# A change to a kernel

A Trainium2 kernel in raw Bass. Each change is traced through the code before it is run; then its result is given, and at the end why.

## The inputs

From the reference program:

~~~python
D_MODEL = 1024
BATCH = 1
SEQ = 1024
DEPTH = 1
MEM_LEN = 256
MLA_HEADS = 8
QK_NOPE_DIM = 64
QK_ROPE_DIM = 32
V_HEAD_DIM = 64
Q_LORA_RANK = 384
KV_LORA_RANK = 256
MLA_OUT = MLA_HEADS * V_HEAD_DIM
CONV_GROUPS = 8
CONV_DIM = 512
CONV_WIDTH = 3
GROUP_DIM = 64
MIX_WIDTH = MLA_OUT + CONV_DIM
IN_PROJ_COLS = Q_LORA_RANK + KV_LORA_RANK + QK_ROPE_DIM + 3 * CONV_DIM
ROPE_THETA = 10000.0
Q_BLOCK = 128
X_HEADS = 4
X_HEAD_DIM = D_MODEL // X_HEADS
PEER_HEADS = 8
PEER_KEYS = 128
PEER_EXPERTS = PEER_KEYS * PEER_KEYS
PEER_QDIM = 128
PEER_TOPK = 16
PEER_BLOCK = 128
EPS = 1e-6
kernel_name = 'hybrid_mla_shortconv_memxattn_peer'
_drawn_inputs = setup_inputs
def setup_inputs(seed: int = 0) -> dict:
    key = jax.random.key(seed)
    ks = iter(jax.random.split(key, 32))
    f32 = jnp.float32
    def nrm(shape, scale):
        return jax.random.normal(next(ks), shape, f32) * scale
    def gain(shape):
        return 1.0 + 0.02 * jax.random.normal(next(ks), shape, f32)
    L = DEPTH
    x = jax.random.normal(next(ks), (BATCH, SEQ, D_MODEL), f32)
    mem = jax.random.normal(next(ks), (BATCH, MEM_LEN, D_MODEL), f32)
    offs = jax.random.randint(next(ks), (BATCH, 1), 0, 1024, dtype=jnp.int32)
    positions = offs + jnp.arange(SEQ, dtype=jnp.int32)[None, :]
    return {
        'x': x,
        'mem': mem,
        'positions': positions,
        'g_mix': gain((L, D_MODEL)),
        'w_in': nrm((L, D_MODEL, IN_PROJ_COLS), D_MODEL ** -0.5),
        'g_q': gain((L, Q_LORA_RANK)),
        'w_uq': nrm((L, Q_LORA_RANK, MLA_HEADS * (QK_NOPE_DIM + QK_ROPE_DIM)), Q_LORA_RANK ** -0.5),
        'g_kv': gain((L, KV_LORA_RANK)),
        'w_ukv': nrm((L, KV_LORA_RANK, MLA_HEADS * (QK_NOPE_DIM + V_HEAD_DIM)), KV_LORA_RANK ** -0.5),
        'conv_w': nrm((L, CONV_WIDTH, CONV_DIM), CONV_WIDTH ** -0.5),
        'g_out': gain((L, MIX_WIDTH)),
        'w_o': nrm((L, MIX_WIDTH, D_MODEL), MIX_WIDTH ** -0.5),
        'g_x': gain((L, D_MODEL)),
        'g_mem': gain((L, D_MODEL)),
        'w_xq': nrm((L, D_MODEL, D_MODEL), D_MODEL ** -0.5),
        'w_xkv': nrm((L, D_MODEL, 2 * D_MODEL), D_MODEL ** -0.5),
        'w_xo': nrm((L, D_MODEL, D_MODEL), D_MODEL ** -0.5),
        'g_ffn': gain((L, D_MODEL)),
        'w_pq': nrm((L, D_MODEL, PEER_HEADS * PEER_QDIM), D_MODEL ** -0.5),
        'sub_keys': nrm((L, PEER_HEADS, 2, PEER_KEYS, PEER_QDIM // 2), (PEER_QDIM // 2) ** -0.5),
        'u_experts': nrm((L, PEER_EXPERTS, D_MODEL), D_MODEL ** -0.5),
        'v_experts': nrm((L, PEER_EXPERTS, D_MODEL), PEER_HEADS ** -0.5),
        'g_final': gain((D_MODEL,)),
    }
def setup_inputs(seed=0):
    import zlib
    import numpy as np
    out = dict(_drawn_inputs(seed))
    spreads = {}
    factors = {'g_q': 3.173, 'g_out': 2.716, 'g_x': 8.0, 'g_mem': 8.0, 'g_ffn': 22.886, 'g_final': 7.96}
    for name, (base, spread) in spreads.items():
        noise = np.random.default_rng([zlib.crc32(name.encode()), seed]).standard_normal(out[name].shape)
        drawn = base * np.exp(spread * noise) if base else spread * noise
        out[name] = __import__('jax').numpy.asarray(drawn.astype(out[name].dtype))
    for name, factor in factors.items():
        out[name] = (out[name] * factor).astype(out[name].dtype)
    return out
~~~

## The kernel

This version passes the check below. Parts that the changes do not touch are left out, as marked.

~~~python
import math
from contextlib import ExitStack
import concourse.bass as bass
from concourse import mybir
F32 = mybir.dt.float32
BF16 = mybir.dt.bfloat16
U32 = mybir.dt.uint32
I32 = mybir.dt.int32
ALU = mybir.AluOpType
ACT = mybir.ActivationFunctionType
AX_X = mybir.AxisListType.X
P = 128
SEQ = 1024
D = 1024
KT = D // P
BLOCKS = SEQ // P
MEM = 256
HEADS = 8
NOPE, ROPE, VDIM = 64, 32, 64
HALF = ROPE // 2
QK = NOPE + ROPE
QRANK, KVRANK = 384, 256
QT, KVT = QRANK // P, KVRANK // P
# ... lines 24 to 27 left out
XHEADS, XDIM = 4, 256
PHEADS, PKEYS, PDIM = 8, 128, 64
# ... lines 30 to 37 left out
HALFC = 512
HB = 2
NG = BLOCKS // HB
GT = HB * P
HH = HB * HEADS
WRING = 4
HSLOTS = 3
WCHUNK = 2048
RING = 6
RECTS = [(0, 1, 16), (1, 1, 8), (2, 2, 5), (4, 4, 3), (8, 8, 1)]
CAND = sum(ni * nj for _, ni, nj in RECTS)
# ... lines 49 to 54 stand in the diff
LEAD = 16
PARTS = [(0, 0, 1), (0, 1, 1), (0, 2, 2), (0, 4, 4)] + [(b, hd, HHALF) for b in range(1, BLOCKS) for hd in (0, HHALF)]
PART_AT = {(b * EXPERTS + hd * TOPK) // 2: n for n, (b, hd, _) in enumerate(PARTS)}
# ... lines 58 to 65 stand in the diff
          ("ox", 2 * HB), ("cb", 2 * HB),
          ("nT", 1), ("pq", 4), ("ps", 2 * HB)]
HALVED = ("head", "wo", "pT", "cb", "nT", "pq", "ps")
def halved_pairs():
    pairs, unit = set(), FIRST_UNITS
    for g in range(1, NG):
        for stage, jobs in STAGES:
# ... lines 73 to 78 left out
def units_before_keys(g):
    units = FIRST_UNITS
# ... lines 81 to 110 left out
C_CQ, C_CKVR, C_CONV, C_UQ, C_UKV, C_HEAD, C_O, C_XQ, C_XK, C_XV, C_XO, C_PQ, C_KEYS = 0, 2, 4, 10, 12, 13, 16, 20, 24, 25, 26, 30, 32
# ... lines 112 to 116 left out
LATE_XQ = 6
# ... lines 118 to 122 left out
    before = sum(LATE_AT_TURN[:turn])
    return [f for f, end in enumerate(LATE_ENDS) if before < end <= before + LATE_AT_TURN[turn]]
assert len(LATE_AT_TURN) == HH + 4 and LATE_ENDS[-2] == sum(LATE_AT_TURN)
def bank_jobs():
    jobs = [("m", "mT", i, "D") for i in range(4)]
    for part in range(KEY_PARTS):
# ... lines 129 to 131 left out
    for g in range(NG):
# ... lines 133 to 142 left out
        add("hx", 2, "D")
        add("gb", 2, "D")
        for b in range(HB + 1):
            if b < HB:
                some("q", (2 * b, 2 * b + 1), "A")
                some("kv", (2 * b, 2 * b + 1), "A")
                some("gss", (b,), "A")
            if b:
                some("qT", (2 * b - 2, 2 * b - 1), "A")
                some("kT", (2 * b - 2, 2 * b - 1), "A")
# ... lines 153 to 160 stand in the diff
            continue
        add("wo", 2 * HB, "D")
        add("hT", 2 * HB, "D")
        add("xq", 2 * HB, "A")
        add("xs", 2 * HB, "A")
        add("pT", 2 * HB, "A")
        add("ox", 2 * HB, "A")
        add("cb", 2 * HB, "D")
        add("nT", 2 * HB, "A")
# ... lines 170 to 223 left out
def layer_kernel(nc, w, out):
    ctx = ExitStack()
    with ctx:
        def at(name, kb, shape, dt=F32):
            size = math.prod(shape[1:]) * (2 if dt == BF16 else 4)
            assert FIRST_BYTE + int(kb * KB) + size <= LAST_BYTE, name
            return nc.alloc_sbuf_tensor_at(name, shape, dt, offset=FIRST_BYTE + int(kb * KB))
        def sem(name):
            return ctx.enter_context(nc.semaphore(name))
# ... lines 233 to 256 left out
        eps = own("eps", [P, 3])
        ss = own("ss", [P, 16])
        std = own("std", [P, 24])
# ... lines 260 to 306 left out
        choice = scores_s[:].rearrange("p b s n -> p b (s n)")
# ... lines 308 to 310 left out
        T = own("T", [P, KT, GT])
# ... lines 312 to 314 left out
        T2 = own("T2", [P, KT, GT])
# ... lines 316 to 320 left out
        xs = at("xs", s0, [P, HB, D])
# ... lines 322 to 327 left out
        lat = at("lat", s0 + 20, [P, LT, GT])
        rtmp = at("rtmp", s0 + 25, [P, 2, 2 * HEADS, HALF])
        krs = at("krs", s0 + 27, [P, HB, ROPE])
        probT = at("probT", s0 + 20, [P, 2, SEQ])
        kT_n = at("kT_n", s0 + 28, [QK, HEADS, GT])
        sq = at("sq", s0 + 28, [P, LT, GT])
# ... lines 334 to 340 stand in the diff
        ang = at("ang", r0 + 32, [P, 4, BLOCKS, HALF])
        mask_f = at("mask_f", r0 + 39, [P, P])
        xqs = at("xqs", r0, [P, 4, WCHUNK])
        values_0 = at("values_0", r0 + 32, [P, 3, WCHUNK])
        xkT = at("xkT", r0 + 56, [P, KT, MEM])
        xo_0 = at("xo_0", s0, [P, WCHUNK])
        xo_1 = at("xo_1", s0 + 28, [P, WCHUNK])
        xo_2b = at("xo_2b", s0 + 24, [P, D])
        posf = at("posf", r0 + 36, [P, BLOCKS])
        invf = at("invf", r0 + 37, [P, HALF])
        posi = at("posi", r0 + 38, [P, BLOCKS], I32)
        ps = ctx.enter_context(nc.psum_tensor("ps", [P, 8, HALFC], F32))
# ... lines 353 to 370 left out
        late_set = sem("late_set")
# ... lines 372 to 377 left out
        bank_set = sem("bank_set")
        act_out = sem("act_out")
# ... lines 380 to 384 left out
        xk_stored = sem("xk_stored")
# ... lines 386 to 413 left out
        rows_in = [sem(f"rows_in{s}") for s in range(RR)]
# ... lines 415 to 425 left out
        def bank(part, stage, i):
            return ps[:, JOB[part, stage, i] % RING, :]
        def filled(eng, part, stage, i):
            eng.wait_ge(bank_set, JOB[part, stage, i] + 1)
        def emptied(eng, part, stage, i):
            n = JOB[part, stage, i]
            eng.wait_ge(act_out if EMPTIER[n] == "A" else dve_out, COUNT[n])
        def chunk_no(g, c):
            return g * CHUNKS + c
        def chunk(no):
            return wbuf[:, no % WRING, :]
# ... lines 437 to 443 left out
        def chunk_in(eng, no):
            eng.wait_ge(w_in[no % WRING], CHUNK_IN[no])
# ... lines 446 to 455 left out
        def tokens(b):
            return slice(b * P, (b + 1) * P)
# ... lines 458 to 464 left out
        def take(gen, n=1):
            for _ in range(n):
                if gen is not None:
                    next(gen, None)
# ... lines 469 to 472 left out
        def _(sp):
# ... lines 474 to 514 left out
            def front(g):
# ... lines 516 to 549 left out
                if g == 0:
                    sp.wait_ge(late_set, 2)
# ... lines 552 to 559 left out
                if g == 0:
                    sp.wait_ge(keys_stored, 16)
                    for c, first, second in ((0, xo_0[:, 0:D], xo_0[:, D:]), (1, xo_1[:, 0:D], xo_1[:, D:]),
                                             (2, xo_2a[:], xo_2b[:]), (3, xo_3[:, 0:D], xo_3[:, D:])):
                        for hh, dst in enumerate((first, second)):
                            sp.dma_start(dst.rearrange("p (t c) -> p t c", t=2), output_weights(c, hh)).then_inc(xo_in[c], 16)
# ... lines 566 to 573 left out
                if g == 1:
                    sp.wait_ge(xk_stored, 16)
# ... lines 576 to 608 left out
        def _(pool):
# ... lines 610 to 630 left out
            made(pool.tensor_copy(mask[:], mask_f[:]))
            for a, n, step, base in ((0, 3, 0, 0), (1, 1, 0, 16), (2, 2, 5, 24), (4, 4, 3, 34), (8, 8, 1, 46)):
                made(pool.iota(ints[:, a:a + n], pattern=[[step, n]], base=base, channel_multiplier=0))
            made(pool.tensor_copy(starts[:], ints[:]))
            assert done[0] == POOL_CONSTS, done[0]
            for n in range(BLOCKS * EXPERTS):
                b, k = n // EXPERTS, n % EXPERTS
# ... lines 638 to 650 stand in the diff
                    pool.wait_ge(ax_set, ADDED_BEFORE[m + 1])
                pool.indirect_dma_start(out=rows[n % RR][:], out_offset=None, in_=w["experts"][:, :],
                                        in_offset=bass.IndirectOffsetOnAxis(ap=idx[:, b % 2, k:k + 1], axis=0))\
                    .then_inc(rows_in[n % RR], 16)
        @block.scalar
        def _(act):
            def root(dst, src, width, times=1.0, bias=0):
                return act.activation(dst, src, ACT.Sqrt, bias=eps[:, bias:bias + 1], scale=times / width)
            def keep_h(b):
# ... lines 660 to 662 left out
                act.copy(acc_v[:, b % 2, :], h[:, b % HB, :]).then_inc(h_set, 1)
            def exp_gates(part):
                act.wait_ge(gate_in, part + 1)
                act.activation(part_gates(part), part_gates(part), ACT.Exp).then_inc(gate_exp, 1)
            def row_work():
                for p in range(PAIRS + 5):
# ... lines 669 to 671 left out
                    if at_pair == 2 and b:
# ... lines 673 to 678 left out
                        root(fstd[:, (b - 1) % 2:(b - 1) % 2 + 1], fss[:, (b - 1) % 2:(b - 1) % 2 + 1], D).then_inc(froot_set, 1)
# ... lines 680 to 709 left out
            def memory_keys():
                for part in range(KEY_PARTS):
                    filled(act, "m", "kv", 2 * part)
                    act.copy(xkT[:, 4 * part:4 * part + 2, :], bank("m", "kv", 2 * part).rearrange("p (k m) -> p k m", k=2))\
                        .then_inc(act_out, 1)
            def late_out(f):
                act.wait_ge(late_set, f + 1)
                if f < LATE_XW:
                    act.copy(xv[:, f % 2, half_cols(f // 2)], late_bank(f)).then_inc(late_act, 1)
                else:
                    act.copy(T2[:, 0:4, tokens(1)], late_bank(f).rearrange("p (m t) -> p m t", m=4)).then_inc(late_act, 1)
            def enter(g, work=None, units=0):
# ... lines 722 to 727 left out
                root(std[:, 0:HB], ss[:, 0:HB], D).then_inc(root_set, 1)
            def front(g, work):
# ... lines 730 to 735 left out
                for i, (first, n) in enumerate(LATENTS):
# ... lines 737 to 743 left out
                    ins.then_inc(act_out, 1)
                take(work, ROOMS[g]["kr"])
                filled(act, g, "kr", 0)
                act.copy(krs[:].rearrange("p b r -> p (b r)"), bank(g, "kr", 0)[:, 0:HB * ROPE]).then_inc(act_out, 1)
                for i in range(2):
                    take(work, ROOMS[g]["gc"])
                    filled(act, g, "gc", i)
                    act.copy(gcb[:, 2 * i:2 * i + 2, :].rearrange("p m t -> p (m t)"), bank(g, "gc", i)).then_inc(act_out, 1)
# ... lines 752 to 754 left out
                root(std[:, 4 + HB:4 + 2 * HB], both[:, HB:2 * HB], KVRANK).then_inc(act_out, 1)
# ... lines 756 to 761 left out
                for b in range(HB + 1):
                    if b < HB:
                        tile = qk[b % 2]
                        for s in range(2):
                            take(work, ROOMS[g]["q"])
                            filled(act, g, "q", 2 * b + s)
                            act.activation(tile[:, 4 * s:4 * s + 4, :],
                                           bank(g, "q", 2 * b + s)[:, 0:QRANK].rearrange("p (h d) -> p h d", h=4),
                                           ACT.Copy, scale=rinv[:, 4 + b:5 + b]).then_inc(act_out, 1)
                        for s in range(2):
# ... lines 772 to 776 left out
                            act.activation(vals_n[:, 4 * s:4 * s + 4, b, :], kv[:, :, NOPE:], ACT.Copy,
                                           scale=rinv[:, 4 + HB + b:5 + HB + b]).then_inc(act_out, 1)
                        filled(act, g, "gss", b)
                        root(gsq[:, 2 * b:2 * b + 2, :].rearrange("p m t -> p (m t)"), bank(g, "gss", b), GDIM).then_inc(act_out, 1)
                    if b == 1 and g:
                        act.drain()
                        act.copy(h[:], xs[:]).then_inc(stream_set, 1)
                        act.drain()
                    if b:
                        take(work, ROOMS[g]["qT"])
                        for s in range(2):
                            i = 2 * (b - 1) + s
                            filled(act, g, "qT", i)
                            act.copy(qT[:, 4 * s:4 * s + 4, tokens(b - 1)],
                                     bank(g, "qT", i)[0:QK, :].rearrange("p (h t) -> p h t", h=4)).then_inc(act_out, 1)
                        for s in range(2):
                            i = 2 * (b - 1) + s
                            filled(act, g, "kT", i)
                            act.copy(kT_n[:, 4 * s:4 * s + 4, tokens(b - 1)],
                                     bank(g, "kT", i)[0:QK, :].rearrange("p (h t) -> p h t", h=4)).then_inc(act_out, 1)
# ... lines 797 to 802 left out
                def turned(i, part):
# ... lines 804 to 810 left out
                    act.copy(probT[:, i % 2, first:first + m], ps[:, 4, 0:m]).then_inc(pt_set, 1)
# ... lines 812 to 836 left out
                def squares(stage, b, col):
                    if (g, stage, b) == (0, "wo", 1):
                        act.wait_ge(late_dve, LATE_WO // 2 + 2)
# ... lines 840 to 843 left out
                def turned_out(stage, i, tile):
                    filled(act, g, stage, i)
                    act.copy(tile[:, 4 * (i % 2):4 * (i % 2) + 4, tokens(i // 2)],
                             bank(g, stage, i).rearrange("p (k t) -> p k t", k=4)).then_inc(act_out, 1)
                def cross_exps(i, before):
# ... lines 849 to 856 left out
                    ins.then_inc(act_out, 1)
                def features_out(stage, i):
                    filled(act, g, stage, i)
                    act.copy(T2[:, 2 * i:2 * i + 2, :].rearrange("p m t -> p (m t)"), bank(g, stage, i)).then_inc(act_out, 1)
                def block_out(stage, b, j):
                    filled(act, g, stage, 2 * b + j)
                    act.copy(T2[:, 4 * j:4 * j + 4, tokens(b)], bank(g, stage, 2 * b + j).rearrange("p (m t) -> p m t", m=4))\
                        .then_inc(act_out, 1)
                def scores_out(b, j):
# ... lines 866 to 880 stand in the diff
                        block_out("xqb", 0, j)
                    for n, i in enumerate((0, 2)):
                        cross_exps(i, n)
                    for i in range(2):
# ... lines 885 to 904 stand in the diff
                    block_squares("cb", 1, 8, 16, 1.0, 0)
                    for i in range(2, 4):
                        turned_out("nT", i, T)
                    take(work, 3)
                    block_queries_out(1)
                    act.wait_ge(xv_stored, 16)
# ... lines 911 to 923 left out
                root(std[:, 12:12 + HB], ss[:, 4:4 + HB], D, XDIM, 2).then_inc(root_set, 1)
# ... lines 925 to 942 left out
                root(std[:, 16:16 + HB], ss[:, 8:8 + HB], D).then_inc(root_set, 1)
# ... lines 944 to 957 left out
            for m in range(2):
# ... lines 959 to 962 left out
                root(std[:, 20 + m:21 + m], ss[:, 12 + m:13 + m], D).then_inc(mem_root, 1)
# ... lines 964 to 974 left out
        def _(pe):
            def open_bank(part, stage, i):
                n = JOB[part, stage, i]
                if n >= RING:
                    pe.wait_ge(act_out if EMPTIER[n - RING] == "A" else dve_out, COUNT[n - RING])
                return ps[:, n % RING, :]
            def turn(part, stage, i, src, tiles=4, rows=P):
                dst = open_bank(part, stage, i)
                for k in range(tiles):
                    tr = pe.transpose(dst[0:rows, k * P:(k + 1) * P], src(k), ident[:])
                tr.then_inc(bank_set, 1)
            def row_work():
                for n in range(-2, 2 * PAIRS):
                    if n >= 0 and OWNED[n]:
# ... lines 989 to 991 left out
                        if n == 0:
                            pe.wait_ge(late_act, LATE_WO // 2 + 1)
                            pe.wait_ge(late_dve, LATE_WO // 2 + 2)
                        pe.wait_ge(diag_set, m + 1)
                        for half in range(2):
                            mm = pe.matmul(ps[:, 6 + half, :], diag[:, m % DIAGS, :], rows[n % RR][:, D + half * HALFC:D + (half + 1) * HALFC],
                                           start=(k == 0), stop=(k == EXPERTS - 2))
                        mm.then_inc(mm_set, 1)
                    yield
            def units(work, n):
                take(work, 2 * n)
# ... lines 1003 to 1007 left out
            def project(g, stage, i, c, src, b, step):
                dst = open_bank(g, stage, i)
                for q in range(2):
# ... lines 1011 to 1014 left out
                    for k in range(4):
                        mm = pe.matmul(dst, src[:, 4 * q + k, tokens(b)],
# ... lines 1017 to 1021 left out
            def features(g, stage, i, cols, step):
                dst = open_bank(g, stage, i)
                for m, (c, col, width) in enumerate(cols):
                    for q in range(2):
# ... lines 1026 to 1030 left out
                        for k in range(4):
                            mm = pe.matmul(dst[:, m * GT:(m + 1) * GT],
# ... lines 1033 to 1040 left out
            def memory_keys():
                for part in range(KEY_PARTS):
# ... lines 1043 to 1047 left out
                    for i in range(2):
                        dst = open_bank("m", "kv", 2 * part + i)
                        for ct in (2 * i, 2 * i + 1):
                            for k in range(KT):
                                first = k % 4 * HALFC + ct * P
                                mm = pe.matmul(dst[:, ct % 2 * MEM:(ct % 2 + 1) * MEM], xqs[:, 2 * part + k // 4, first:first + P],
                                               memT[:, k, :], start=(k == 0), stop=(k == KT - 1))
                        mm.then_inc(bank_set, 1)
            def late_work():
                for f in range(LATE_XW):
# ... lines 1058 to 1063 left out
                    for k in range(KT):
                        mm = pe.matmul(late_bank(f), memT[:, k, m * P:(m + 1) * P],
# ... lines 1066 to 1074 left out
                for half in range(2):
                    for q in range(2):
                        c = C_O + 2 * half + q
                        chunk_in(pe, chunk_no(0, c))
                        for k in range(4):
                            mm = pe.matmul(late_bank(LATE_WO + half), T2[:, 4 * q + k, tokens(1)],
# ... lines 1081 to 1087 left out
                for m in range(4):
                    for q in range(2):
                        for k in range(4):
                            mm = pe.matmul(late_bank(LATE_XQ)[:, m * P:(m + 1) * P], xqs[:, q, k * HALFC + m * P:k * HALFC + (m + 1) * P],
# ... lines 1092 to 1095 left out
            def front(g, work):
# ... lines 1097 to 1116 left out
                dst = open_bank(g, "ss", 0)
                pe.wait_ge(sq_set, (g + 1) * 3)
                for b in range(HB):
                    for k in range(LT):
                        col = b if k < QT else HB + b
                        mm = pe.matmul(dst[:, col:col + 1], sq[:, k, tokens(b)], ones[:, 0:1],
# ... lines 1123 to 1128 left out
                for b in range(HB + 1):
                    if b < HB:
                        for s in range(2):
                            dst = open_bank(g, "q", 2 * b + s)
                            chunk_in(pe, chunk_no(g, C_UQ + s))
                            for k in range(QT):
                                mm = pe.matmul(dst[:, 0:QRANK], lat[:, k, tokens(b)],
# ... lines 1136 to 1140 left out
                        for s in range(2):
                            dst = open_bank(g, "kv", 2 * b + s)
                            for k in range(KVT):
                                first = k * D + s * HALFC
                                mm = pe.matmul(dst, lat[:, QT + k, tokens(b)],
# ... lines 1146 to 1149 left out
                        dst = open_bank(g, "gss", b)
# ... lines 1151 to 1163 left out
                def score(i):
                    b, hd = i % HB, i // HB
                    n = key_blocks(g, i) * P
                    dst = head_scores(i, n)
# ... lines 1168 to 1191 left out
                def weigh(i):
# ... lines 1193 to 1199 left out
                    for k in range(blocks):
                        v = head_vals(g, hd)[:, k * VDIM:(k + 1) * VDIM] if k < g * HB else vals_n[:, hd, k - g * HB, :]
                        mm = pe.matmul(ps[:, 5, i % 8 * VDIM:(i % 8 + 1) * VDIM], probT[:, i % 2, k * P:(k + 1) * P], v,
                                       start=(k == 0), stop=(k == blocks - 1))
                    mm.then_inc(weigh_set, 1)
# ... lines 1205 to 1227 left out
                def turn_stream(i):
                    if g == 0 and i >= 2:
                        pe.wait_ge(late_dve, LATE_WO // 2 + 2)
# ... lines 1231 to 1238 left out
                def block_cross_queries(b, j):
                    emptied(pe, g, "hT", 2 * b + 1)
                    pe.wait_ge(xq_turned, 2 * XHEADS)
                    dst = open_bank(g, "xqb", 2 * b + j)
                    for m in range(4):
                        for q in range(2):
                            for k in range(4):
                                mm = pe.matmul(dst[:, m * P:(m + 1) * P], xqs[:, 2 * j + q, k * HALFC + m * P:k * HALFC + (m + 1) * P],
                                               T[:, 4 * q + k, tokens(b)], start=(q == 0 and k == 0), stop=(q == 1 and k == 3))
                    mm.then_inc(bank_set, 1)
                def cross_scores(i):
                    half, b = i // HB, i % HB
                    if g:
                        chunk_in(pe, chunk_no(g, C_XK))
                        emptied(pe, g, "xq", 2 * half + 1)
                        keys = chunk(chunk_no(g, C_XK)).rearrange("p (k m) -> p k m", k=KT)
                    else:
                        emptied(pe, "m", "kv", 2)
                        emptied(pe, "m", "kv", 3)
                        if i == 1:
                            pe.wait_ge(late_act, LATE_WO // 2 + 1)
                        else:
                            emptied(pe, g, "xqb", 2 * b + half)
                        keys = xkT
                    dst = open_bank(g, "xs", i)
                    for hh in range(2):
                        for dt in range(2):
                            n = 2 * (2 * half + hh) + dt
                            mm = pe.matmul(dst[:, hh * MEM:(hh + 1) * MEM], T2[:, n, tokens(b)], keys[:, n, :],
                                           start=(dt == 0), stop=(dt == 1))
                    mm.then_inc(bank_set, 1)
# ... lines 1270 to 1272 left out
                def cross_values(i):
# ... lines 1274 to 1276 left out
                    dst = open_bank(g, "ox", i)
                    for m in range(2):
                        for t in range(2):
                            first = t * D + (2 * i + m) * P
                            mm = pe.matmul(dst[:, m * GT:(m + 1) * GT], values[:, first:first + P], T[:, 2 * i + t, :],
                                           start=(t == 0), stop=(t == 1))
                    mm.then_inc(bank_set, 1)
                def block_cross_values(b, j):
                    emptied(pe, g, "pT", 2 * b + 1)
                    dst = open_bank(g, "oxb", 2 * b + j)
                    for m in range(4):
                        for t in range(2):
                            mm = pe.matmul(dst[:, m * P:(m + 1) * P], xv[:, t, (4 * j + m) * P:(4 * j + m + 1) * P],
                                           T[:, 2 * (2 * j + m // 2) + t, tokens(b)], start=(t == 0), stop=(t == 1))
                    mm.then_inc(bank_set, 1)
                def cross_out(i, n_units):
                    half, b = i // HB, i % HB
                    if g:
                        emptied(pe, g, "ox", 2 * HB - 1)
                    else:
                        emptied(pe, g, "oxb", 2 * b + 1)
                    project(g, "cb", i, C_XO + 2 * half, T2, b, spaced(work, n_units, 8))
                def turn_normed(i):
                    bb = g * HB + i // 2
                    pe.wait_ge(hn_set, bb + 1)
                    turn(g, "nT", i, lambda k: hn[:, bb % 3, (4 * (i % 2) + k) * P:(4 * (i % 2) + k + 1) * P])
# ... lines 1303 to 1312 stand in the diff
                                mm = pe.matmul(dst[:, m * P:(m + 1) * P],
                                               chunk(chunk_no(g, C_PQ + q))[:, k * HALFC + m * P:k * HALFC + (m + 1) * P],
                                               T[:, 4 * q + k, tokens(b)], start=(q == 0 and k == 0), stop=(q == 1 and k == 3))
                                if m == 3 and q == 1 and k == 3:
                                    mm.then_inc(bank_set, 1)
                                if step:
                                    step(8 * m + 4 * q + k)
                def scores(b, j):
                    keys = chunk(chunk_no(g, C_KEYS))
                    chunk_in(pe, chunk_no(g, C_KEYS))
                    i = 4 * b + 2 * j
                    banks = [open_bank(g, "ps", i + c) for c in range(2)]
                    if g == 0 and j == 0:
# ... lines 1326 to 1332 stand in the diff
                                           keys[c * PDIM:(c + 1) * PDIM, hd * PKEYS:(hd + 1) * PKEYS], start=True, stop=True)
# ... lines 1334 to 1368 stand in the diff
                        block_cross_values(1, j)
                    cross_out(1, 4)
                    cross_out(3, 2)
                    units(work, 1)
                    for i in range(2, 4):
                        turn_normed(i)
# ... lines 1375 to 1420 left out
            emptied(pe, "m", "mT", 3)
            memory_keys()
            late = late_work()
            work = row_work()
            front(0, work)
            for g in range(1, NG):
                front(g, work)
            rest_of(work)
        @block.vector
# ... lines 1430 to 1436 stand in the diff
                for first in range(0, len(sets), 4):
                    some = sets[first:first + 4]
                    def scores(c, hd):
                        return psc[:, c * PHEADS + first_hd + hd, :]
                    for c, hd in some:
                        dve.max(best_v[:, c * heads + hd, 0:8], scores(c, hd))
# ... lines 1443 to 1516 left out
                dve.tensor_copy(idx[:, b % 2, first_hd * TOPK:(first_hd + heads) * TOPK], sel_f[:, 0, some]).then_inc(idx_set, 1)
# ... lines 1518 to 1567 left out
            parts_done = [0]
            def piece(upto):
                if parts_done[0] < upto and next(chosen, None) == "part":
                    parts_done[0] += 1
# ... lines 1572 to 1626 left out
            def late_out(f):
                dve.wait_ge(late_set, f + 1)
                if f < LATE_XW:
                    dve.tensor_copy(xv[:, f % 2, half_cols(f // 2)], late_bank(f)).then_inc(late_dve, 1)
                else:
                    dve.tensor_tensor(h[:, 1, half_cols(f - LATE_WO)], h[:, 1, half_cols(f - LATE_WO)], late_bank(f), ALU.add)\
                        .then_inc(late_dve, 1)
# ... lines 1634 to 1645 left out
            def front(g, work):
# ... lines 1647 to 1753 left out
                    dve.tensor_tensor(T2[:, 0:4, tokens(b)], bank(g, "oT", b).rearrange("p (k t) -> p k t", k=4),
                                      gains(G_OUT, 4), ALU.mult).then_inc(dve_out, 1)
# ... lines 1756 to 1763 left out
                    dve.tensor_tensor(T[:, 4 * q:4 * q + 4, tokens(b)], bank(g, "hT", i).rearrange("p (k t) -> p k t", k=4),
                                      gains(G_X + 4 * q, 4), ALU.mult).then_inc(dve_out, 1)
# ... lines 1766 to 1775 left out
                    dve.tensor_reduce(xmx[:, b, 2 * half:2 * half + 2], bank(g, "xs", i).rearrange("p (h m) -> p h m", h=2),
                                      AX_X, ALU.max, negate=True)
# ... lines 1778 to 1780 left out
                def inverse(first, n, root_no):
                    dve.wait_ge(root_set, roots(g, root_no))
                    dve.reciprocal(rinv[:, first:first + n], std[:, first:first + n])
                    dve.drain()
                def normed(b):
                    dve.wait_ge(gffn_in, 16 * (g + 1))
                    dve.scalar_tensor_tensor(out=hn[:, (g * HB + b) % 3, :], in0=h[:, b, :], scalar=rinv[:, 16 + b:17 + b],
                                             in1=g_ffn[:], op0=ALU.mult, op1=ALU.mult).then_inc(hn_set, 1)
                if g == 0:
                    for i in (0, 2):
                        add_to_h(g, "wo", i)
                    for i in range(2):
                        turned_h(i)
                    inverse(12, 1, 3)
# ... lines 1795 to 1822 stand in the diff
                    take(work, 4)
                    scale_x(1)
                    take(work, 3)
                    return
                for i in range(2 * HB):
                    take(work, ROOMS[g]["wo"])
                    add_to_h(g, "wo", i)
                take(work, ROOMS[g]["hT"] - 1)
# ... lines 1831 to 1858 left out
            dve.memset(eps[:, 2:3], XDIM * EPS).then_inc(dve_set, 1)
# ... lines 1860 to 1900 left out
def kernel(**inputs):
# ... lines 1902 to 1905 left out
    one = {k: v[0] for k, v in g.items() if k != "g_final"}
    w_in = one["w_in"]
    at = np.cumsum([0, QRANK, KVRANK + ROPE, CONV, CONV, CONV])
    gate_b, gate_c, hx = (w_in[:, at[i]:at[i + 1]] for i in (2, 3, 4))
# ... lines 1910 to 1937 left out
~~~

## The check

Each version is built for the chip and then run in the instruction-level simulator with its race detector on. The run must end, and the outputs must be finite and agree with the reference within bounds. A version can fail by a data race, a semaphore race, a deadlock, NaN or inf, wrong values, a read of memory that it has not written, or a refusal by the build. The simulator fills memory that was never written with NaN and refuses most reads of bytes that still belong to an earlier tile.

## Change 1, to the kernel above

~~~diff
--- before.py
+++ after.py
@@ -49,6 +49,7 @@
 PAIRS = SEQ * TOPK * PHEADS // P // 2
 BLOCK_PAIRS = EXPERTS // 2
 RR = 8
+SLOT_ORDER = (4, 5, 6, 0, 1, 2, 3, 7)
 OWN, ROWS_A_TURN = 3, 4
 DIAGS = 4
 HHALF = PHEADS // 2
@@ -58,8 +59,8 @@
 PARTS_BEFORE = [sum(first < b for first, *_ in PARTS) for b in range(BLOCKS + 1)]
 ROOM = {"x": 3, "xT": 1, "c": 3, "kr": 1, "gc": 3, "hx": 3, "gb": 3, "q": 1, "kv": 1, "qT": 1, "head": 1, "oT": 1,
         "wo": 3, "hT": 2, "xq": 2, "xs": 1, "pT": 2, "ox": 1, "cb": 2, "nT": 2, "pq": 3, "ps": 1}
-FEWER = {"x": 3, "gc": 1, "hx": 1, "gb": 1, "wo": 1, "kr": 1, "hT": 1, "pT": 1, "oT": 1, "ps": 1}
-FIRST_UNITS = 13
+FEWER = {"x": 3, "gc": 2, "hx": 1, "gb": 1, "wo": 1, "kr": 1, "hT": 1, "pT": 1, "oT": 1, "ps": 1}
+FIRST_UNITS = 15
 ROOMS = [dict((stage, 0) for stage in ROOM)] + [dict((stage, n - (FEWER.get(stage, 0) if g == 1 else 0)) for stage, n in ROOM.items()) for g in range(1, NG)]
 STAGES = [("x", 1), ("xT", 2 * HB), ("c", 3), ("kr", 1), ("gc", 2), ("hx", 2), ("gb", 2), ("q", 2 * HB), ("kv", 2 * HB),
           ("qT", 2 * HB), ("head", HH + 4), ("oT", HB), ("wo", 2 * HB), ("hT", 1), ("xq", 2 * HB), ("xs", 2 * HB), ("pT", 1),
@@ -153,8 +154,8 @@
         add("oT", HB, "D")
         if g == 0:
             for stage, at, who in (("wo", (0, 2), "D"), ("hT", (0, 1), "D"), ("xqb", (0, 1), "A"), ("xs", (0, 2), "A"), ("pT", (0, 1), "A"),
-                                   ("oxb", (0, 1), "A"), ("cb", (0, 2), "D"), ("hT", (2, 3), "D"), ("nT", (0, 1), "A"),
-                                   ("pqb", (0,), "A"), ("ps", (0, 1), "A"), ("xqb", (3,), "A"), ("xs", (1, 3), "A"),
+                                   ("oxb", (0, 1), "A"), ("cb", (0, 2), "D"), ("nT", (0, 1), "A"), ("hT", (2, 3), "D"),
+                                   ("pqa", (0,), "A"), ("psa", (0,), "A"), ("pqb", (0,), "A"), ("ps", (0, 1), "A"), ("xqb", (3,), "A"), ("xs", (1, 3), "A"),
                                    ("pT", (2, 3), "A"), ("oxb", (2, 3), "A"), ("cb", (1, 3), "D"), ("nT", (2, 3), "A"),
                                    ("pqb", (1,), "A"), ("ps", (4, 5), "A"), ("pq", (2, 3), "A"), ("ps", (2, 3, 6, 7), "A")):
                 some(stage, at, who)
@@ -334,7 +335,7 @@
         g_ffn = at("g_ffn_b", s0 + 20, [P, D])
         junk = at("junk", s0 + 16, [P, D], BF16)
         r0 = s0 + 36
-        rows = [at(f"rows{s}", r0 + 8 * s, [P, 2 * D]) for s in range(RR)]
+        rows = [at(f"rows{s}", r0 + 8 * s, [P, 2 * D]) for s in SLOT_ORDER]
         first_junk = at("first_junk", s0 + 34, [P, D], BF16)
         mems = at("mems", s0, [P, 2, D])
         memx = at("memx", s0 + 8, [P, 2, D])
@@ -638,13 +639,16 @@
                 if n % 2 == 0 and n // 2 in PART_AT:
                     pool.wait_ge(idx_set, PART_AT[n // 2] + 1)
                 m = n - RR
-                if n == 0:
+                if n == 3:
                     pool.wait_ge(xq_stored, 16 * 4)
+                    pool.wait_ge(late_set, LATE_XQ + 1)
+                elif n == 5:
+                    filled(pool, 0, "xqb", 3)
+                elif n == RR - 1:
+                    filled(pool, 0, "xs", 2 * HB - 1)
+                    pool.wait_ge(xk_stored, 16)
                 if m < 0:
-                    filled(pool, 0, "xqb", 3)
-                    if n == RR - 1:
-                        filled(pool, 0, "xs", 2 * HB - 1)
-                        pool.wait_ge(xk_stored, 16)
+                    pass
                 elif OWNED[m]:
                     pool.wait_ge(mm_set, OWN_BEFORE[m + 1])
                 else:
@@ -866,15 +870,22 @@
                     for c in range(2):
                         i = 4 * b + 2 * j + c
                         filled(act, g, "ps", i)
-                        first = (c * PHEADS + j * 4) * PKEYS
-                        act.copy(choice[:, b, first:first + HALFC], bank(g, "ps", i)).then_inc(act_out, 1)
+                        first, lo = (c * PHEADS + j * 4) * PKEYS, PKEYS if g + b + j == 0 else 0
+                        act.copy(choice[:, b, first + lo:first + HALFC], bank(g, "ps", i)[:, lo:]).then_inc(act_out, 1)
                 def block_squares(stage, b, col, dst, times, bias):
                     squares(stage, b, col)
                     act.drain()
                     root(std[:, dst + b:dst + b + 1], ss[:, col + b:col + b + 1], D, times, bias).then_inc(root_set, 1)
                 def block_queries_out(b):
                     filled(act, g, "pqb", b)
-                    act.copy(T2[:, 0:4, tokens(b)], bank(g, "pqb", b).rearrange("p (m t) -> p m t", m=4)).then_inc(act_out, 1)
+                    first = 0 if b else 1
+                    act.copy(T2[:, first:4, tokens(b)], bank(g, "pqb", b)[:, first * P:].rearrange("p (m t) -> p m t", t=P)).then_inc(act_out, 1)
+                def first_head_out():
+                    filled(act, g, "pqa", 0)
+                    act.copy(T2[:, 0, tokens(0)], bank(g, "pqa", 0)[:, 0:P]).then_inc(act_out, 1)
+                    filled(act, g, "psa", 0)
+                    act.copy(choice[:, 0, :].rearrange("p (c n) -> p c n", c=2)[:, :, 0:PKEYS],
+                             bank(g, "psa", 0)[:, 0:2 * PKEYS].rearrange("p (c n) -> p c n", c=2)).then_inc(act_out, 1)
                 if g == 0:
                     block_squares("wo", 0, 4, 12, XDIM, 2)
                     for j in range(2):
@@ -885,20 +896,24 @@
                         turned_out("pT", i, T)
                     for j in range(2):
                         block_out("oxb", 0, j)
-                    block_squares("wo", 1, 4, 12, XDIM, 2)
+                    root(std[:, 22:23], eps[:, 0:1], D)
                     block_squares("cb", 0, 8, 16, 1.0, 0)
                     for i in range(2):
                         turned_out("nT", i, T)
+                    first_head_out()
+                    block_squares("wo", 1, 4, 12, XDIM, 2)
                     block_queries_out(0)
                     scores_out(0, 0)
                     late_out(LATE_XQ)
+                    exp_gates(0)
                     keep_h(0)
+                    take(work)
                     block_out("xqb", 1, 1)
                     for n, i in enumerate((1, 3)):
                         cross_exps(i, 2 + n)
-                    exp_gates(0)
                     for i in range(2, 4):
                         turned_out("pT", i, T)
+                    take(work)
                     for j in range(2):
                         block_out("oxb", 1, j)
                     take(work, 6)
@@ -1303,10 +1318,29 @@
                 def queries(i, n_units):
                     features(g, "pq", i, [(C_PQ + 3 * (i // 2), (2 * i + m) % 4 * P, HALFC) for m in range(2)],
                              spaced(work, n_units, 16))
+                def first_queries():
+                    for q in range(2):
+                        emptied(pe, g, "nT", q)
+                        if q == 0:
+                            dst = open_bank(g, "pqa", 0)
+                        chunk_in(pe, chunk_no(g, C_PQ + q))
+                        for k in range(4):
+                            mm = pe.matmul(dst[:, 0:P], chunk(chunk_no(g, C_PQ + q))[:, k * HALFC:k * HALFC + P],
+                                           T[:, 4 * q + k, tokens(0)], start=(q == 0 and k == 0), stop=(q == 1 and k == 3))
+                    mm.then_inc(bank_set, 1)
+                def first_scores():
+                    keys = chunk(chunk_no(g, C_KEYS))
+                    chunk_in(pe, chunk_no(g, C_KEYS))
+                    dst = open_bank(g, "psa", 0)
+                    emptied(pe, g, "pqa", 0)
+                    for c in range(2):
+                        mm = pe.matmul(dst[:, c * PKEYS:(c + 1) * PKEYS], T2[c * PDIM:(c + 1) * PDIM, 0, tokens(0)],
+                                       keys[c * PDIM:(c + 1) * PDIM, 0:PKEYS], start=True, stop=True)
+                    mm.then_inc(bank_set, 1)
                 def block_queries(b, step=None):
                     emptied(pe, g, "nT", 2 * b + 1)
                     dst = open_bank(g, "pqb", b)
-                    for m in range(4):
+                    for m in range(0 if b else 1, 4):
                         for q in range(2):
                             chunk_in(pe, chunk_no(g, C_PQ + q))
                             for k in range(4):
@@ -1326,7 +1360,7 @@
                         emptied(pe, g, "pqb", b)
                     else:
                         emptied(pe, g, "pq", 2 * j + 1)
-                    for hd in range(4 * j, 4 * j + 4):
+                    for hd in range(4 * j + (1 if g + b + j == 0 else 0), 4 * j + 4):
                         for c in range(2):
                             mm = pe.matmul(banks[c][:, hd % 4 * PKEYS:(hd % 4 + 1) * PKEYS],
                                            T2[c * PDIM:(c + 1) * PDIM, hd, tokens(b)],
@@ -1334,35 +1368,38 @@
                             if hd % 4 == 3:
                                 mm.then_inc(bank_set, 1)
                 if g == 0:
-                    take(late, 2)
+                    take(late, 1)
                     for i in range(2):
                         turn_stream(i)
-                        take(late, 1)
+                    take(late, 2)
                     for j in range(2):
                         block_cross_queries(0, j)
-                    cross_scores(0)
-                    take(late, 1)
-                    cross_scores(2)
-                    take(late, 7)
+                    for i in (0, 2):
+                        cross_scores(i)
+                    take(late, 5)
                     for i in range(2):
                         turn_cross(i)
-                    take(late, 2)
+                    take(late, 1)
                     for j in range(2):
                         block_cross_values(0, j)
-                    take(late, 2)
+                    take(late, 1)
                     for i in (0, 2):
                         cross_out(i, 0)
+                    take(late, 6)
+                    for i in range(2):
+                        turn_normed(i)
                     for i in range(2, 4):
                         turn_stream(i)
-                    take(late, 5)
-                    for i in range(2):
-                        turn_normed(i)
+                    first_queries()
+                    take(late, 1)
+                    first_scores()
                     block_queries(0)
                     scores(0, 0)
                     rest_of(late)
                     block_cross_queries(1, 1)
                     for i in (1, 3):
                         cross_scores(i)
+                    units(work, 2)
                     for i in range(2, 4):
                         turn_cross(i)
                     for j in range(2):
@@ -1430,7 +1467,10 @@
         def _(dve):
             def topk(part):
                 b, first_hd, heads = PARTS[part]
-                emptied(dve, b // HB, "ps", b % HB * 4 + 2 * (first_hd // HHALF) + 1)
+                if part:
+                    emptied(dve, b // HB, "ps", b % HB * 4 + 2 * (first_hd // HHALF) + 1)
+                else:
+                    emptied(dve, 0, "psa", 0)
                 psc = scores_s[:, b % HB]
                 steps_t, picks_t = steps[b % HB][:, first_hd:first_hd + heads], picks[b % HB][:, first_hd:first_hd + heads]
                 sets = [(c, hd) for c in range(2) for hd in range(heads)]
@@ -1795,28 +1835,30 @@
                     for i in (0, 2):
                         cross_biggest(i)
                     spread(0)
-                    for f in (LATE_WO, LATE_WO + 1):
-                        late_out(f)
+                    late_out(LATE_WO)
                     for i in (0, 2):
                         add_to_h(g, "cb", i)
+                    inverse(16, 1, 4)
+                    normed(0)
+                    late_out(LATE_WO + 1)
                     for i in range(2, 4):
                         turned_h(i)
-                    inverse(16, 1, 5)
-                    normed(0)
                     while parts_done[0] < 1:
                         piece(1)
-                    inverse(13, 1, 4)
+                    for _ in range(5):
+                        piece(2)
+                    take(work)
+                    while parts_done[0] < 2:
+                        piece(2)
+                    inverse(13, 1, 5)
                     for i in (1, 3):
                         cross_biggest(i)
-                    for _ in range(2):
-                        piece(2)
                     spread(1)
-                    for _ in range(2):
-                        piece(2)
+                    take(work)
                     for i in (1, 3):
                         for _ in range(3):
                             take(work)
-                            piece(2)
+                            piece(3)
                         add_to_h(g, "cb", i)
                     inverse(17, 1, 6)
                     normed(1)
~~~

### Trace

1. Hunks in order.
- `SLOT_ORDER` permutes row slots over `r0`; names change order, sizes do not.
- `FEWER["gc"]` 1→2, `FIRST_UNITS` 13→15: work-unit counts.
- `bank_jobs`, g=0: `nT` 0,1 moves ahead of `hT` 2,3; `pqa` 0 and `psa` 0 are new ring jobs.
- Pool: the waits before gathers 0..7 are split over n=3, 5, 7.
- ACT: `scores_out` and `block_queries_out` skip head 0 of block 0. `first_head_out` is new. The `wo` 1 squares move after the `cb` 0 squares. A dummy root goes to `std[:, 22:23]`. `exp_gates(0)` is earlier; two `take(work)` are added.
- PE: `first_queries` and `first_scores` are new, late takes are redistributed, and `units(work, 2)` is added.
- DVE: part 0 waits on `psa`; root numbers 4 and 5 swap; pieces and takes move.

2. Slots. The list gives `rows[0..2]` at r0+32, +40, +48; `rows[3..6]` at r0+0, +8, +16, +24; `rows[7]` at r0+56. Each is 2048 fp32 = 8 KiB, and the union is the old 64 KiB. `values_0` is 3×8 KiB from r0+32, exactly rows 0..2. `xqs` is rows 3..6 and `xkT` is row 7.

3. Can gather 0 overwrite `values_0` too soon? It no longer waits on `xqb` 3. It still waits `idx_set` ≥ 1 through `PART_AT[0]`. That increment follows DVE `topk(0)`, which waits for `psa` emptied by ACT, which waits for PE's `first_scores`. The late XW matmuls feed `xv`, which `block_cross_values(0, j)` reads before that point on PE. Matmuls complete in program order, so they have ended. `ang`, `mask_f` and `posf` shared these bytes with `values_0` earlier still. Closed.

4. Gather 3 writes `xqs[:, 0]` and gather 4 writes `xqs[:, 1]`. Readers are the stores (`xq_stored` 64), `block_cross_queries(0, 0)`, and late XQ with q=0,1. The wait `late_set` ≥ 7 is that last one. Gathers 5 and 6 write `xqs[:, 2]` and `[:, 3]`, read last by `block_cross_queries(1, 1)`, which fills `xqb` 3: waited at n=5. Gather 7 writes `xkT`, read last by `cross_scores(3)`: `filled(pool, 0, "xs", 3)` and `xk_stored`. Gathers 8 onward keep their old branch. Every slot is covered by a wait of its own gather or of an earlier one on Pool.

5. Job order on PE: `wo` 0,2; `hT` 0,1; `xqb` 0,1; `xs` 0,2; `pT` 0,1; `oxb` 0,1; `cb` 0,2; `nT` 0,1; `hT` 2,3; `pqa`; `psa`; `pqb` 0; `ps` 0,1; `xqb` 3; `xs` 1,3. The PE calls come in that order. DVE empties `wo`, `hT` 0,1, `cb` 0,2, `hT` 2,3, `cb` 1,3: same order. ACT empties `oxb`, `nT`, `pqa`, `psa`, `pqb` 0, `ps` 0,1, `xqb` 3: same order. `COUNT` therefore agrees.

6. Ring distance 6: `pqa` needs `cb` 0, `psa` needs `cb` 2, `pqb` 0 needs `nT` 0, `ps` 0 needs `nT` 1, `ps` 1 needs `hT` 2, `xqb` 3 needs `hT` 3, `xs` 1 needs `pqa`. All are emptied by engine code that does not need the new job. No cycle. `open_bank` works by modulo for any offset; lines that tie fixed banks 4 and 5 to the ring are left out.

7. Root numbers. ACT increments: `wo` 0 (3), `cb` 0 (4), `wo` 1 (5), `cb` 1 (6). DVE calls `inverse(12,1,3)`, `(16,1,4)`, `(13,1,5)`, `(17,1,6)`. They match. The dummy root does not increment. Column 22 is inside `std` [P, 24], and the memory roots use 20 and 21. Its input `eps[:, 0:1]` is also its bias, already used by ACT.

8. Late takes. Before, 2+1+1+1+7+2+2 = 16 came ahead of `turn_stream(2)`. Now it is 1+2+5+1+1+6 = 16. That matters because `turn_stream(2)` waits `late_dve` ≥ 4, which needs both late `wo` halves issued. DVE's `late_out(LATE_WO)` stands before `add_to_h("cb")`, while PE's `cross_out` needs only ACT's `oxb` and `xs` and the `xo_in` loads, so PE reaches the late halves either way. `late_out(LATE_WO + 1)` follows `normed(0)`; PE issues its matmuls before `turn_normed`. No cycle. Fewer late takes (9 rather than 14) precede `block_cross_values(0, 0)`, which reads `xv`. The printed assertion on `LATE_ENDS` puts earlier late work inside the head turns, and 16 tail matmuls fit two `wo` halves of eight. The yields are left out.

9. `take(late, 1)` after `first_queries` starts XQ, which needs `hT` 2,3 in `T`. DVE runs `turned_h(2)` and `(3)` before `topk(0)`, so PE is released before DVE waits on `psa`.

10. Head 0 coverage. `pqa` gives `T2[:, 0, tokens(0)]`; `pqb` 0 fills columns 128..511 and is copied to `T2[:, 1:4]`, three tiles of 128. `first_scores` waits `pqa`. `psa` columns 0..255 go to `choice` 0..127 and 1024..1151, the sets s=0 and s=8. `scores(0,0)` fills heads 1..3, columns 128..511, and `scores_out` copies with lo=128. Sets s=0..3 and s=8..11 are complete, with no unwritten column read. The `hd % 4 == 3` increments remain. Part 0 is one head, so `psa` suffices; part 1 waits `ps` 1.

11. `first_scores` writes one bank from operands at partitions 0..63 and 64..127. Is that a conflict? The Trainium skill's PSUM page says different row tiles into one bank and quadrant can collide, with nothing ordering them. The ordinary `scores` uses `banks[c]`, one per row tile. Here c=0 and c=1 share `dst` with no wait between. On silicon this is a hazard. Whether the simulator models concurrency inside one PE queue is not settled by any line. Values are unaffected in order: disjoint columns, `start=True` each.

12. Unit counts. DVE gains two takes, ACT two, PE `units(work, 2)`; `FIRST_UNITS` gains two, and `gc` at g=1 loses two (two jobs, one each). They balance. PE's second unit reaches n=0,1 and waits `diag_set`. ACT has one unit before the `pT` it must take from PE, and DVE has one before `spread(1)`. If the diagonal for row 0 needed ACT's second unit, this would hang; the producer lines are left out.

13. `exp_gates(0)` waits `gate_in` 1. DVE makes it from `psa`, while ACT has already emptied `psa` and `ps` 0,1. DVE's `topk(1)` is served too. `keep_h(0)` precedes ACT's first unit.

14. Weighing. Slots, counts, root numbers and takes close on printed lines. Two matters remain: the shared bank of `first_scores` (possible B) and the unit lag at `diag_set` (possible D). Neither is certain. The riskiest new access is gather 0 over `values_0`, closed by `pool.wait_ge(idx_set, PART_AT[n // 2] + 1)`. The forecast is a pass, with the bank conflict as first alternative.

Verdict before the run: it passes the check (chance of passing: 63 in 100).

### Result

The version failed with a data race.

~~~text
PsumBankConflict: PSUM bank conflict (core 0): PE WRITE(ps) and the earlier PE WRITE(ps) both use PSUM bank 2, partitions 0-31, and nothing orders them: the earlier instruction is PE instruction #636 and engine PE is only synchronized with PE instructions through #631. PSUM collision: two Tensor Engine matmuls from different row tiles (stationary operands at SBUF partitions 0 and 64, tiling mode 64x128) write the same PSUM bank quadrant (partitions 0-127 and 0-127) without ordering. The PE array runs different row tiles of one tiling mode concurrently; on trn2 this is NRT error 1004 (PSUM_COLLISION) at 4 or more fp32 columns per matmul and silently wrong sums at 1-2 columns.
Prior Instruction I-13024 :  PE Matmult wait:S[act_out]>=38 out=[dt.float32@ps_set+1024:[[4096, 128], [1, 128]]] in=[dt.float32@wbuf_116_set:[[8192, 64], [1, 128]], dt.float32@T2_121_set:[[2048, 64], [1, 128]]] start_tensor_calc=True stop_tensor_calc=True tile_size=(64, 128) tile_position=(0, 0) 
Current Instruction I-13025 :  PE Matmult out=[dt.float32@ps_set+1152:[[4096, 128], [1, 128]]] in=[dt.float32@wbuf_116_set+524288:[[8192, 64], [1, 128]], dt.float32@T2_121_set+131072:[[2048, 64], [1, 128]]] start_tensor_calc=True stop_tensor_calc=True tile_size=(64, 128) tile_position=(64, 0)  update:S[bank_set]++1
~~~

## Trying a fix

Step 11 found this. In `first_scores`, I-13024 is c=0 (row tile 0, `ps` offset 1024, bank 2) and I-13025 is c=1 (row tile 64, offset 1152, 128 columns on). Waiting for c=0's completion orders them and leaves every ring job in its bank.

~~~diff
--- before.py
+++ after.py
@@ -371,4 +371,5 @@
         xq_turned = sem("xq_turned")
         late_set = sem("late_set")
+        first_half_set = sem("first_half_set")
         late_act = sem("late_act")
         late_dve = sem("late_dve")
@@ -1335,6 +1336,10 @@
                     emptied(pe, g, "pqa", 0)
                     for c in range(2):
+                        if c:
+                            pe.wait_ge(first_half_set, 1)
                         mm = pe.matmul(dst[:, c * PKEYS:(c + 1) * PKEYS], T2[c * PDIM:(c + 1) * PDIM, 0, tokens(0)],
                                        keys[c * PDIM:(c + 1) * PDIM, 0:PKEYS], start=True, stop=True)
+                        if c == 0:
+                            mm.then_inc(first_half_set, 1)
                     mm.then_inc(bank_set, 1)
                 def block_queries(b, step=None):
~~~

The c=0 matmul alone raises `first_half_set`, and c=1 starts only after that completion, so the two row tiles no longer write bank 2 together. The wait needs nothing from another engine, `bank_set` still rises once per job, and one semaphore is added. What remains is what the stop may have hidden: the unit lag at `diag_set` after `units(work, 2)`, or a later race over the permuted row slots. Chance of passing: 83 in 100.

The patched version passed the check.

The pass confirms that ordering the two matmuls of `first_scores` closes the conflict, and that neither the `diag_set` lag nor the row slots stopped this run; the patched version was not run on a chip. The patch cures the fault, because c=1 now waits for c=0's completion. It gives up the overlap of the two row tiles. One ring job and bank per `c`, as in `scores`, is another place to mend.

## Why change 1 failed

The rule that decides comes from the Trainium skill's PSUM page: two row tiles may not write one bank and quadrant at the same time, and software must keep them apart. Disjoint columns do not help, and neither does queue order. Before the change head 0 went through `scores` with the other heads, where `banks[c]` gave each row tile a bank of its own.

A chip would be harmed: the unordered writes can raise error 1004, which was measured for matmuls of four or more fp32 columns.

The trace in hindsight. Step 11 reached the exact pair and the right rule, then left the outcome open with "Whether the simulator models concurrency inside one PE queue is not settled by any line". The stated check runs a race detector, and two row tiles of one tiling mode on one bank and quadrant with nothing ordering them are such a race. "Values are unaffected in order" helps only where the two matmuls do not overlap in time, and nothing here kept the two row tiles from overlapping. Step 14 then ranked the fault as merely possible and forecast a pass.

Step 3 is not contradicted: matmuls complete in program order, and the patched version keeps the same `idx_set` wait before gather 0. Completion order does not keep two row tiles from running at the same time, which is what step 11 needed.

The second suspicion, a hang at `diag_set` (steps 12 and 14), is not borne out: the patched version keeps those takes and `units(work, 2)` and passed.

To carry over. When a change merges matmul outputs into one PSUM bank and quadrant, compare the start partitions of their stationary operands. Different row tiles, such as contractions of 64 rows at partitions 0 and 64, must not write there at the same time, even on disjoint columns: give them separate banks or order them, for example with a wait.
